# A change to a kernel

A Trainium2 kernel in raw Bass. Each change is traced through the code before it is run; then its result is given, and at the end why.

## The inputs

From the reference program:

~~~python
D_MODEL = 1024
BATCH = 1
SEQ = 512
DEPTH = 2
N_BRANCHES = 4
BRANCH_WIDTH = D_MODEL // 4
HEAD_DIM = 64
N_HEADS = BRANCH_WIDTH // HEAD_DIM
HGRN_CHUNK = 64
IDX_HEADS = 8
IDX_DIM = 32
TOPK_MAX = 256
Q_BLOCK = 128
ROPE_THETA = 10000.0
RWKV_W_LORA = 32
RWKV_A_LORA = 32
RWKV_V_LORA = 32
RWKV_G_LORA = 64
RWKV_COLS = 3 * BRANCH_WIDTH + RWKV_W_LORA + RWKV_A_LORA + RWKV_G_LORA
D_FF = 4 * D_MODEL
NORM_EPS = 1e-6
RWKV_GN_EPS = 64e-5
MASK_VALUE = -1e30
COL_SIZES = (
    BRANCH_WIDTH, BRANCH_WIDTH, BRANCH_WIDTH, BRANCH_WIDTH,
    BRANCH_WIDTH, BRANCH_WIDTH, BRANCH_WIDTH,
    IDX_HEADS * IDX_DIM, IDX_DIM, IDX_HEADS,
    RWKV_COLS,
    BRANCH_WIDTH, BRANCH_WIDTH, BRANCH_WIDTH, N_HEADS,
    N_BRANCHES * D_MODEL,
)
IN_COLS = sum(COL_SIZES)
kernel_name = 'hybrid_gated_hgrn2_dsa_rwkv7_fox'
F32 = jnp.float32
_drawn_inputs = setup_inputs
def setup_inputs(seed: int = 0) -> dict:
    key = jax.random.key(seed)
    ks = jax.random.split(key, 32)
    W = BRANCH_WIDTH
    def nrm(k, shape, scale):
        return scale * jax.random.normal(k, shape, F32)
    def gain(k, n):
        return 1.0 + nrm(k, (DEPTH, n), 0.02)
    return {
        'x': nrm(ks[0], (BATCH, SEQ, D_MODEL), 1.0),
        'norm_mix_pre': gain(ks[1], D_MODEL),
        'norm_mix_post': gain(ks[2], D_MODEL),
        'norm_mlp_pre': gain(ks[3], D_MODEL),
        'norm_mlp_post': gain(ks[4], D_MODEL),
        'w_in': nrm(ks[5], (DEPTH, D_MODEL, IN_COLS), D_MODEL ** -0.5),
        'w_branch': nrm(ks[6], (DEPTH, N_BRANCHES, W, D_MODEL), W ** -0.5),
        'w_out': nrm(ks[7], (DEPTH, D_MODEL, D_MODEL), D_MODEL ** -0.5),
        'hgrn_lb_logits': nrm(ks[8], (DEPTH, W), 1.0),
        'hgrn_norm_w': gain(ks[9], HEAD_DIM),
        'fox_f_bias': 2.0 + nrm(ks[10], (DEPTH, N_HEADS), 0.5),
        'rwkv_mu': jax.random.uniform(ks[11], (DEPTH, RWKV_COLS), F32),
        'rwkv_w0': -3.0 + nrm(ks[12], (DEPTH, W), 1.0),
        'rwkv_w2': nrm(ks[13], (DEPTH, RWKV_W_LORA, W), 0.5 * RWKV_W_LORA ** -0.5),
        'rwkv_a0': nrm(ks[14], (DEPTH, W), 0.5),
        'rwkv_a2': nrm(ks[15], (DEPTH, RWKV_A_LORA, W), RWKV_A_LORA ** -0.5),
        'rwkv_g2': nrm(ks[16], (DEPTH, RWKV_G_LORA, W), RWKV_G_LORA ** -0.5),
        'rwkv_k_k': 0.85 + nrm(ks[17], (DEPTH, W), 0.05),
        'rwkv_k_a': 1.0 + nrm(ks[18], (DEPTH, W), 0.05),
        'rwkv_r_k': nrm(ks[19], (DEPTH, N_HEADS, HEAD_DIM), 0.1),
        'rwkv_ln_w': gain(ks[20], W),
        'rwkv_ln_b': nrm(ks[21], (DEPTH, W), 0.02),
        'rwkv_v0': nrm(ks[22], (DEPTH - 1, W), 0.5),
        'rwkv_v1': nrm(ks[23], (DEPTH - 1, W, RWKV_V_LORA), W ** -0.5),
        'rwkv_v2': nrm(ks[24], (DEPTH - 1, RWKV_V_LORA, W), RWKV_V_LORA ** -0.5),
        'w_up': nrm(ks[25], (DEPTH, D_MODEL, D_FF), D_MODEL ** -0.5),
        'w_down': nrm(ks[26], (DEPTH, D_FF, D_MODEL), D_FF ** -0.5),
    }
def setup_inputs(seed=0):
    import zlib
    import numpy as np
    out = dict(_drawn_inputs(seed))
    spreads = {}
    factors = {'norm_mlp_pre': 2.72,
     'norm_mlp_post': 2.907,
     'hgrn_norm_w': 13.517,
     'rwkv_ln_w': 19.107,
     'rwkv_ln_b': 18.539,
     'norm_mix_post': 2.749,
     'fox_f_bias': 5.521,
     'rwkv_r_k': 4.058}
    for name, (base, spread) in spreads.items():
        noise = np.random.default_rng([zlib.crc32(name.encode()), seed]).standard_normal(out[name].shape)
        drawn = base * np.exp(spread * noise) if base else spread * noise
        out[name] = jnp.asarray(drawn.astype(out[name].dtype))
    for name, factor in factors.items():
        out[name] = (out[name] * factor).astype(out[name].dtype)
    return out
~~~

## The kernel

This version passes the check below. Parts that the changes do not touch are left out, as marked.

~~~python
import numpy as np
import concourse.bass as bass
from concourse import mybir
from contextlib import ExitStack
LAYERS, T, D = 2, 512, 1024
P = 128
KT = D // P
W = D // 4
HD = 64
H = W // HD
NT = T // P
FT = W // P
IH, IDIM, TOPK = 8, 32, min(256, T // 4)
QUARTERS = 4
# ... lines 15 to 40 left out
DENSE = [(name, i) + UNIT[name] for name, i0, i1 in ORDER for i in range(i0, i1)]
MLP0 = len(DENSE)
BANK0 = -MLP0 % 4
INDEX = {(n, i): k for k, (n, i, _, _) in enumerate(DENSE)}
TAKEN_BY = {e: [sum(x[3] == e for x in DENSE[:k + 1]) for k in range(MLP0)] for e in ("act", "dve")}
ACT0, DVE0 = TAKEN_BY["act"][-1], TAKEN_BY["dve"][-1]
UNITS = MLP0 + 16 * QUARTERS
# ... lines 48 to 68 left out
SLOT = [slot_of(c) for c in range(CHUNKS)]
# ... lines 70 to 83 left out
def schedule():
    reach, taken, gated = {}, {}, {}
    at = 0
    def place(key, steps, limit):
        nonlocal at
        at = max(at, min(at + steps, END[INDEX[limit]]))
        reach[key], taken[key], gated[key] = at, at - TAKE_LAG, at - GATE_LAG
# ... lines 91 to 93 left out
        at = max(at, end)
# ... lines 95 to 97 left out
    for lv in range(8):
# ... lines 99 to 114 left out
    for i in range(16):
        for n in range(2):
            place(("b_att", i, n), FILL["b_att"][n][i % 2], ("gate1", 3))
            taken[("b_att", i, n)] = held
    all_of("C", ("gate1", 3))
# ... lines 120 to 133 stand in the diff
    for i in range(4):
        place(("d_prep", i), FILL["d_prep"][i], ("gate3", 3))
    taken[("d_prep", 3)] = at
    held = at
    for i in range(16):
        for n in range(2):
            place(("d_att", i, n), FILL["d_att"][n], ("gate3", 3))
            taken[("d_att", i, n)] = held
    all_of("branches", ("branch3", KT - 1))
    all_of("rest", ("out", KT - 1))
# ... lines 144 to 150 stand in the diff
for name, n in (("pre", 8), ("post", 8), ("mpre", 8), ("mpost", 8), ("hgw", 1), ("lb0", 2), ("lb1", 2),
                ("foxb", 1), ("mu", 7), ("w0", 2), ("a0", 2), ("kk", 2), ("ka", 2), ("rk", 2), ("lnw", 2),
# ... lines 153 to 156 left out
PAR = NPAR + 256 + 64 + 256
# ... lines 158 to 164 left out
LEVELS = [2 ** i for i in range(7)]
def constants():
# ... lines 167 to 172 left out
    def rot(dim):
        half, r = dim // 2, j % dim
# ... lines 175 to 204 left out
    def at(self, layer, k):
        return self.handle, layer * self.per_layer + k
    def up(self, times=1):
        self.count += times
        return self.handle, 1
def trunk_kernel(nc, x_in, wproj, wmerge, wrest, par_in, con_in, mask_in, rope_in, out):
# ... lines 211 to 213 left out
    MUL, ADD, SUB = ALU.mult, ALU.add, ALU.subtract
    ctx = ExitStack()
    with ctx:
        def sb(name, shape, dt=f32):
            return ctx.enter_context(nc.sbuf_tensor(name, shape, dt))
# ... lines 219 to 226 left out
        def signal(name, per_layer):
            signals.append(Signal(ctx.enter_context(nc.semaphore(name)), name, per_layer))
            return signals[-1]
        x = sb("x", [P, KT, T])
        hn = [sb(f"hn_{n}", [P, KT, T], f32r) for n in ("hi", "lo")]
        y0 = nc.sbuf_base
# ... lines 233 to 244 left out
        slab = sb("slab", [P, 20, FT * T])
        assert nc.sbuf_base == slab0 + 20 * FT * T * 4
        wx = [nc.alloc_sbuf_tensor_at(f"wx_{n}", [P, 2, CH], dt, offset=slab0 + i * FT * T * 4)
              for n, dt, i in (("hi", f32r, 4), ("lo", f32r, 6), ("raw", f32, 6))]
# ... lines 249 to 254 stand in the diff
        xsq = mix
        u = [nc.alloc_sbuf_tensor_at(f"u_{n}", [P, KT, T], f32r, offset=slab0 + (8 + 4 * i) * FT * T * 4)
             for i, n in enumerate(("hi", "lo"))]
# ... lines 258 to 260 left out
        msk = sb("msk", [P, 2 * len(LEVELS) * P], u8)
        par = sb("par", [P, PAR])
        tmp = sb("tmp", [P, 4, T])
        rstd = sb("rstd", [P, T])
        small = sb("small", [P, T])
        iw = sb("iw", [P, NT, IH])
        st = sb("st", [P, FT, HD])
        lb = sb("lb", [P, 2, FT])
        col = sb("col", [P, 8, 8])
# ... lines 270 to 272 left out
        ps = [ctx.enter_context(nc.psum_tensor(f"bank{i}", [P, 512], f32)) for i in range(8)]
        def S(i, half=None):
            v = slab[:, i, :].rearrange("p (t n) -> p t n", t=FT)
            return v if half is None else v[:, half, :]
        def C(name, lo=0, hi=P, n=P):
            return con[lo:hi, CC[name]:CC[name] + n]
        def pcol(name, i=0, lo=0, hi=P):
            return par[lo:hi, PC[name] + i:PC[name] + i + 1]
# ... lines 281 to 303 stand in the diff
        v2w = par[0:32, NPAR + 320:NPAR + 576]
        once = ctx.enter_context(nc.semaphore("tables_loaded"))
# ... lines 306 to 314 left out
        carrier = ctx.enter_context(nc.semaphore("wait_carrier"))
# ... lines 316 to 320 left out
        dense_done = signal("dense_done", UNITS)
        w_hi_done = signal("weights_hi_ready", CHUNKS)
        w_split = signal("weights_split", CHUNKS)
        act_took = signal("act_took_dense", ACT0)
# ... lines 325 to 331 stand in the diff
        o_sq = signal("out_squared", KT + 4)
        d_sq = signal("down_squared", KT + 4)
# ... lines 334 to 413 left out
        c_til = signal("c_operands_ready", 1)
        c_tr = signal("c_transposed", 6)
# ... lines 416 to 427 stand in the diff
        c_uu = signal("c_solution_taken", NT)
        c_y = signal("c_outputs_ready", NT)
        c_yu = signal("c_outputs_taken", NT)
        c_s = signal("c_state_update_ready", NT)
        c_st = signal("c_state_ready", NT + 1)
        c_sum = signal("c_state_summed", NT)
# ... lines 434 to 519 left out
        def _(pe):
# ... lines 521 to 523 left out
            for L in layers():
# ... lines 525 to 547 left out
                def dense(place_):
                    for s_ in range(step[0], REACH[place_]):
                        d = sum(e <= s_ for e in END)
                        name, i, kind, _ = DENSE[d]
                        k = s_ - (END[d - 1] if d else 0)
                        c = CHUNK_OF[d]
                        src = u if name in RAW or name == "out" else hn
                        if k == 0:
                            begin(d)
                        if name == "bs":
                            pe.wait_ge(*h_norm.at(L, k + 1))
                        o_ = bank(d)
                        if kind == "tm":
                            tt = 2 * i + k // 4
                            pair = SLOT[c - i]
                            for k_ in (2 * (k % 4), 2 * (k % 4) + 1):
                                ins = product3(o_[:, (tt % 2) * W:(tt % 2 + 1) * W].rearrange("p (a n) -> p a n", a=2),
                                               [h[:, k_, tt * P:(tt + 1) * P] for h in src],
                                               [w[:, pair:pair + 2, k_ * P:(k_ + 1) * P] for w in wsp], k_ == 0, k_ == KT - 1)
                        elif kind == "br":
                            ins = product3(o_[:, :], weights(c, i % 4 * FT + k), [v[:, int(name[-1]) % 2, k, :] for v in y],
                                           k == 0, k == FT - 1)
                        else:
                            ins = product3(o_[:, :], weights(c, k), [v[:, k, :] for v in src], k == 0, k == KT - 1)
                        if s_ + 1 == END[d]:
                            ins.then_inc(*dense_done.up())
                    step[0] = REACH[place_]
# ... lines 575 to 668 left out
                def lora_out(i_, b):
                    lo = i_ // FT * 32
# ... lines 671 to 683 left out
                k_ = S(1)
                for lv in range(8):
                    dense(("a_level", lv))
                    pe.wait_ge(*a_ops.at(L, lv + 1))
                    for pair in (0, 2):
                        if lv:
                            pe.wait_ge(*a_sc_used.at(L, (lv - 1) * NT + pair + 2))
                        for i in range(4):
                            c, t = pair + i // 2, i % 2
                            cs = slice(c * P, (c + 1) * P)
                            for b in (pair, pair + 1):
                                lo = (b % 2) * HD
# ... lines 696 to 719 left out
                for c in range(NT):
# ... lines 721 to 724 left out
                    for t in range(FT):
                        for h in (2 * t, 2 * t + 1):
                            lo = (h % 2) * HD
# ... lines 728 to 733 left out
                    for h in range(H):
                        lo, t = (h % 2) * HD, h // 2
# ... lines 736 to 763 left out
                for b in range(1, NT):
                    for t in range(2):
                        if n_ix:
                            pe.wait_ge(*b_relu.at(L, n_ix))
                        for j in range(4):
                            lo = j * IDIM
# ... lines 770 to 795 left out
                for t in range(FT):
                    pe.wait_ge(*c_sq.at(L, t + 1))
                    mm(ps[4 + t][:, :], C("blk"), S(5, t), start=True, stop=True).then_inc(*c_ss.up())
                dense(("c_prep", 0))
                for t in range(FT):
# ... lines 801 to 803 left out
                    mm(ps[6 + t][:, :], C("blk"), S(0, t), start=True, stop=True).then_inc(*c_ss.up())
# ... lines 805 to 807 left out
                for src in (8, 5, 14):
                    for half in range(2):
                        if n_tr >= 4:
                            pe.wait_ge(*(c_trv if n_tr % 2 else c_tru).at(L, 1))
                        for cc in range(2):
                            for t in range(FT):
                                ins = pe.transpose(ps[4 + (n_tr + 2) % 4][:, cc * 256 + t * P:cc * 256 + (t + 1) * P],
                                                   S(src)[:, t, (2 * half + cc) * P:(2 * half + cc + 1) * P], C("ident"))
                        ins.then_inc(*c_tr.up())
                        n_tr += 1
                pe.wait_ge(*c_tru.at(L, 2))
# ... lines 819 to 928 stand in the diff
                dense(("c_norm", 0))
                for t in range(FT):
                    pe.wait_ge(*c_csq.at(L, t + 1))
                    if t == 0:
                        pe.wait_ge(*c_st.at(L, NT + 1))
                    mm(ps[6 + t][:, :], C("blk"), S(5, t), start=True, stop=True).then_inc(*c_var.up())
# ... lines 935 to 950 left out
                pe.wait_ge(*act_took.at(L, TAKEN_BY["act"][INDEX[("dv", 1)]]))
# ... lines 952 to 958 left out
                for k in range(KT):
# ... lines 960 to 964 left out
                    for m in range(2):
                        ins = out_rows_of(m, k)
                        if k == KT - 1:
                            ins.then_inc(*dense_done.up())
                for m in (2, 3):
# ... lines 970 to 972 left out
                    ins.then_inc(*dense_done.up())
# ... lines 974 to 1021 left out
                last = QUARTERS - 1
# ... lines 1023 to 1041 left out
        def _(act):
            fn = act.activation
            def link(ins, sig=act_step):
                ins.then_inc(*sig.up())
                act.wait_ge(*sig.at(L, sig.count))
# ... lines 1047 to 1075 left out
            for L in layers():
# ... lines 1077 to 1111 left out
                def take(place_):
                    take_steps(TAKEN_TO[place_], REACH[place_] - TAKE_LAG)
# ... lines 1114 to 1292 left out
                if L:
                    act.wait_ge(*c_vh.at(0, 1))
                    fn(S(11, 0)[0:32, :], ps[5][0:32, :], ACT.Copy).then_inc(*c_vhc.up())
# ... lines 1296 to 1316 left out
                fn(col[:, 3, :], col[:, 4, :], ACT.Exp, scale=-fade).then_inc(*c_exd.up())
# ... lines 1318 to 1320 left out
                take(("c_prep", 0))
                tmf = [slab[:, i, :] for i in (1, 2, 4)]
                for n_tr in (0, 2, 4):
# ... lines 1324 to 1347 stand in the diff
                    fn(rhs_[:, :, 1, :], ps[4][:, 0:P].rearrange("p (t v) -> p t v", v=HD), ACT.Copy).then_inc(*c_bu.up())
                    take(("c_out", c, 0))
                    act.wait_ge(*c_u.at(L, c + 1))
                    fn(R_[:, 256:512], ps[5][:, 0:256], ACT.Copy).then_inc(*c_uu.up())
                    take(("c_out", c, 1))
# ... lines 1353 to 1359 stand in the diff
                    fn(S(5, t), S(3, t), ACT.Square).then_inc(*c_csq.up())
                take(("c_norm", 1))
# ... lines 1362 to 1370 left out
                fn(s5, s5, ACT.Ln, bias=C("ones", SM_F, SM_F + H, 1)).then_inc(*d_ln.up())
                take(("d_prep", 0))
                for h in range(H):
                    act.wait_ge(*d_bc.at(L, h + 1))
                    fn(S(14 + h // 2, h % 2), ps[4 + h][:, :], ACT.Copy).then_inc(*d_bcu.up())
# ... lines 1376 to 1380 left out
                def out_taken(m, n=None):
                    cols = slice(0, T) if n is None else HALF[n]
                    act.wait_ge(*(out_half.at(L, m - 3) if n == 0 else dense_done.at(L, outs + m + 1)))
                    if n == 0 and m > 4:
                        act.wait_ge(*added.at(L, m - 4))
                    b_ = ps[(4 + m) % 8][:, cols]
                    if n == 0:
                        fn(mix[:, m, cols], b_, ACT.Copy)
                    fn(tmp[:, m % 4, cols] if m else rstd[:, :], b_, ACT.Square).then_inc(*o_sq.up())
                    if n != 0:
                        fn(mix[:, m, cols], b_, ACT.Copy).then_inc(*act_took.up())
# ... lines 1392 to 1395 left out
                for m in range(4, KT):
                    act.wait_ge(*merged.at(L, 2 * KT + m + 1))
                    fn(u[0][:, m, :], acc[:, m, :], ACT.Copy).then_inc(*m_hi.up())
# ... lines 1399 to 1457 left out
                last = QUARTERS - 1
# ... lines 1459 to 1489 left out
        def _(pool):
            pool.memset(v1st[:, :, :], 0.0).then_inc(cleared, 1)
            for L in layers():
                def lo_pieces(s_):
                    for n in range(4):
                        cs = slice(n * W, (n + 1) * W)
# ... lines 1496 to 1540 left out
        def _(dve):
            tt, ts, stt = dve.tensor_tensor, dve.tensor_scalar, dve.scalar_tensor_tensor
            def link(ins, sig=dve_step):
                ins.then_inc(*sig.up())
                dve.wait_ge(*sig.at(L, sig.count))
# ... lines 1546 to 1565 left out
            dve.tensor_copy(ident_r, C("ident"))
# ... lines 1567 to 1572 left out
            for L in layers():
                def carry_wait():
                    dve.sem_inc(carrier, 1)
# ... lines 1576 to 1609 left out
                def gated(place_):
                    gated_to(GATED_TO[place_])
# ... lines 1612 to 1832 left out
                def top_k(masked, probs):
                    top = {1: col[:, 0, :], 2: col[:, 3, :], 3: col[:, 4, :]}
# ... lines 1835 to 1864 left out
                for t in range(FT):
                    carry_wait()
# ... lines 1867 to 1902 left out
                for t in range(FT):
                    tt(S(0, t), ps[6 + t][:, :], S(14, t), MUL)
# ... lines 1905 to 1964 stand in the diff
                link(ins, c_cen)
                dve.wait_ge(*c_var.at(L, 2))
# ... lines 1967 to 1980 left out
                dve.wait_ge(*dense_done.at(L, INDEX[("branch0", KT - 1)] + 1))
# ... lines 1982 to 1989 left out
                carry_wait()
# ... lines 1991 to 2007 left out
                def gather(total, n, k, sig):
                    return tt(total[:, HALF[n]], total[:, HALF[n]], tmp[:, k, HALF[n]], ADD).then_inc(*sig.up())
# ... lines 2010 to 2080 left out
def pack_weights(inputs):
# ... lines 2082 to 2086 left out
    for l in range(LAYERS):
# ... lines 2088 to 2096 left out
        for n in range(4):
            for i in range(KT):
                cs = slice(P * i, P * (i + 1))
# ... lines 2100 to 2105 left out
def pack_params(inputs):
    par = np.zeros((LAYERS, P, PAR), np.float32)
# ... lines 2108 to 2135 left out
    con, msk, rope = constants()
# ... lines 2137 to 2146 left out
~~~

## The check

Each version is built for the chip and then run in the instruction-level simulator with its race detector on. The run must end, and the outputs must be finite and agree with the reference within bounds. A version can fail by a data race, a semaphore race, a deadlock, NaN or inf, wrong values, a read of memory that it has not written, or a refusal by the build. The simulator fills memory that was never written with NaN and refuses most reads of bytes that still belong to an earlier tile. The race detector takes semaphore waits and drains, with what follows from them, as order. Queue order serves between TensorE's matmuls and transposes, except in the row-tile case below; on another engine it does not order a compute instruction's write after an earlier compute instruction's read, whatever the distance. It also counts as data races, when nothing orders them, two engines on one PSUM bank and 32-partition quadrant, reads included; two matmuls from different row tiles of one tiling mode into one bank and quadrant; and two Pool instructions in which different Q7 cores both read or both write the same 16 partitions, the cores being counted from each operand's start partition. A wait on an engine's compute instruction covers its earlier compute instructions. Most reads of SBUF or PSUM bytes last written under another tensor's name are refused, padding included.

## Change 1, to the kernel above

~~~diff
--- before.py
+++ after.py
@@ -120,14 +120,15 @@
     place("c_start", FILL["c_start"], ("gate2", 2))
     for i in range(2):
         place(("c_prep", i), FILL["c_prep"][i], ("gate2", 2))
-    for c in range(NT):
+    for g in range(NT // 2):
         for n in range(2):
-            place(("c_mask", c, n), FILL["c_mask"][n], ("gate2", 2))
+            place(("c_mask", g, n), FILL["c_mask"][n], ("gate2", 2))
         for lv in range(1, 7):
             for n in range(2):
-                place(("c_level", c, lv, n), FILL["c_level"][n], ("gate2", 2))
-        for i in range(3):
-            place(("c_out", c, i), FILL["c_out"][i], ("gate2", 2))
+                place(("c_level", g, lv, n), FILL["c_level"][n], ("gate2", 2))
+        for c in (2 * g, 2 * g + 1):
+            for i in range(4 - c % 2):
+                place(("c_out", c, i), FILL["c_out"][c % 2][i], ("gate2", 2))
     for i in range(2):
         place(("c_norm", i), FILL["c_norm"], ("dv", 1))
     all_of("D", ("gate2", 3))
@@ -144,7 +145,7 @@
     return reach, taken, gated
 TAKE_LAG, GATE_LAG = 4, 2
 FILL = {"a_level": (8, 8, 8, 8, 8, 8, 8, 8), "a_keys": 2, "a_chunk": 2, "a_norm": 4, "b_rope": (8, 4, 4, 3, 3, 3, 3), "b_ix": 1, "b_topk": (5, 6),
-        "b_att": ((1, 1), (1, 0)), "c_start": 4, "c_prep": (16, 13), "c_mask": (1, 3), "c_level": (1, 1), "c_out": (1, 1, 0), "c_norm": 4,
+        "b_att": ((1, 1), (1, 0)), "c_start": 4, "c_prep": (16, 13), "c_mask": (2, 3), "c_level": (2, 2), "c_out": ((1, 1, 2, 2), (1, 1, 0)), "c_norm": 4,
         "d_prep": (20, 10, 5, 5), "d_att": (1, 1)}
 REACH, TAKEN_TO, GATED_TO = schedule()
 PC, _n = {}, 0
@@ -249,6 +250,7 @@
         wy = [nc.alloc_sbuf_tensor_at(f"wy_{n}", [P, 2, CH], dt, offset=y0 + i * 2 * FT * T * 4)
               for n, dt, i in (("hi", f32r, 0), ("lo", f32r, 1), ("raw", f32, 1))]
         extra = (wx, wy)
+        y_f = nc.alloc_sbuf_tensor_at("y_f32", [P, 4, FT * T], f32, offset=y0)
         acc = slab[:, 16:20, :].rearrange("p a (t n) -> p (a t) n", n=T)
         mix = slab[:, 0:4, :].rearrange("p a (t n) -> p (a t) n", n=T)
         cum = [nc.alloc_sbuf_tensor_at(f"cum_{n}", [P, T], f32r, offset=slab0 + (4 * FT + i) * T * 4) for i, n in enumerate(("hi", "lo"))]
@@ -281,23 +283,27 @@
         def gain_col(name, m):
             return npre[:, m:m + 1] if name == "npre" else pcol(name, m)
         def heads(ap):
-            return ap.rearrange("p (h t) -> p h t", h=H)
+            return ap.rearrange("p (h t) -> p h t", t=P)
         def over_heads(ap):
             return ap[:, None, :].to_broadcast([P, H, P])
+        def over_pair(ap):
+            return ap[:, None, :].to_broadcast([P, 2 * H, P])
         def halves(ap, n, half):
             return ap.rearrange("p (b two n) -> p b two n", two=2, n=n)[:, :, half, :]
         def packed(ap, n):
             return ap.rearrange("p (b n) -> p b n", n=n)
-        def level_half(side, k, n, half):
+        def level_half(side, k, n, half, nh=H):
             m = (side * len(LEVELS) + k) * P
             v = halves(msk[:, m:m + P], n, half)
-            return v[:, None, :, :].to_broadcast([P, H, P // (2 * n), n])
+            return v[:, None, :, :].to_broadcast([P, nh, P // (2 * n), n])
         def level(side, k):
             m = (side * len(LEVELS) + k) * P
             return over_heads(msk[:, m:m + P])
         def half(i):
             return slab[:, i // 2, (i % 2) * T:(i % 2 + 1) * T]
-        c_halves = [half(i) for i in (24, 25, 26, 27, 28, 29, 31, 18, 19)]
+        c_lt = [half(24), rstd[:, :]]
+        c_halves = [half(25), half(26), half(27), slab[:, 14, :], y_f[:, 0, :], half(31)]
+        c_pps = [slab[:, 9, :], y_f[:, 2, :]]
         c_pairs = [slab[:, 12, :], slab[:, 13, :]]
         lora = par[:, NPAR:NPAR + 256]
         v1w = par[:, NPAR + 256:NPAR + 320].rearrange("p (t n) -> p t n", t=FT)
@@ -325,7 +331,7 @@
         dve_took = signal("dve_took_dense", DVE0 + 16 * QUARTERS)
         relu_done = signal("relu_ready", 8 * QUARTERS)
         hid_hi = signal("hidden_hi_ready", 8 * QUARTERS)
-        dve_step = signal("dve_step", 192)
+        dve_step = signal("dve_step", 182)
         act_step = signal("act_step", 9)
         in_sq = signal("entry_squared", 2 * KT)
         entry_added = signal("entry_squares_added", 1)
@@ -416,12 +422,12 @@
         c_tru = signal("c_transposes_taken_even", 3)
         c_trv = signal("c_transposes_taken_odd", 3)
         c_m = signal("c_pairwise_ready", 6 * NT)
-        c_mu = signal("c_pairwise_masked", 6 * NT)
-        c_x1 = signal("c_inverse_started", NT)
-        c_pp = signal("c_level_product_ready", 6 * NT)
-        c_ppu = signal("c_level_product_masked", 6 * NT)
-        c_xx = signal("c_level_inverse_ready", 11 * NT)
-        c_xxu = signal("c_level_inverse_taken", 11 * NT)
+        c_mu = signal("c_pairwise_masked", 7 * NT)
+        c_x1 = signal("c_inverse_started", NT // 2)
+        c_pp = signal("c_level_product_ready", 6 * NT // 2)
+        c_ppu = signal("c_level_product_masked", 6 * NT // 2)
+        c_xx = signal("c_level_inverse_ready", 11 * NT // 2)
+        c_xxu = signal("c_level_inverse_taken", 11 * NT // 2)
         c_b = signal("c_rhs_ready", NT)
         c_bu = signal("c_rhs_taken", NT)
         c_u = signal("c_solution_ready", NT)
@@ -819,110 +825,136 @@
                 pe.wait_ge(*c_trv.at(L, 2))
                 RT, AA, KK, BB = S(6), S(7), S(8), S(5)
                 tm = [slab[:, i, :].rearrange("p (c n) -> p c n", c=NT) for i in (1, 2, 4)]
-                LTm, MTm, RBm, RKm, X_, XT_, R_, *PPs = c_halves
-                for c in range(NT):
+                MTm, RBm, RKm, X_, XT_, R_ = c_halves
+                def pairwise(c, a_, b_, banks, col0, last=True):
                     cs = slice(c * P, (c + 1) * P)
-                    for i, ops in ((0, ((BB, AA), (KK, AA))), (2, ((BB, RT), (KK, RT))), (4, ((AA, BB),))):
-                        if i == 2:
-                            dense(("c_mask", c, 0))
-                            if c:
-                                pe.wait_ge(*c_yu.at(L, c))
-                                pe.wait_ge(*c_sum.at(L, c))
-                            else:
-                                pe.wait_ge(*c_tru.at(L, 3))
-                                pe.wait_ge(*c_trv.at(L, 3))
-                        if i == 4:
-                            pe.wait_ge(*c_mu.at(L, 6 * c + 2))
-                        for m, (a_, b_) in enumerate(ops):
-                            for t in range(FT):
-                                for side in range(2):
-                                    lo = side * HD
-                                    ins = mm(ps[4 + (i + side) % 4][:, (m * 2 + t) * P:(m * 2 + t + 1) * P],
-                                             a_[lo:lo + HD, t, cs], b_[lo:lo + HD, t, cs], start=True, stop=True)
-                                    if m == len(ops) - 1 and t == FT - 1:
-                                        ins.then_inc(*c_m.up())
-                    dense(("c_mask", c, 1))
-                    pe.wait_ge(*c_mu.at(L, 6 * c + 6))
-                    pe.wait_ge(*c_x1.at(L, c + 1))
+                    for t in range(FT):
+                        for side in range(2):
+                            lo = side * HD
+                            ins = mm(banks[side][:, col0 + t * P:col0 + (t + 1) * P],
+                                     a_[lo:lo + HD, t, cs], b_[lo:lo + HD, t, cs], start=True, stop=True)
+                            if last and t == FT - 1:
+                                ins.then_inc(*c_m.up())
+                for g in range(NT // 2):
+                    c0, c1 = 2 * g, 2 * g + 1
+                    pairwise(c0, BB, AA, (ps[4], ps[5]), 0, False)
+                    pairwise(c0, KK, AA, (ps[4], ps[5]), 256)
+                    dense(("c_mask", g, 0))
+                    if g:
+                        pe.wait_ge(*c_yu.at(L, c0))
+                        pe.wait_ge(*c_sum.at(L, c0))
+                    else:
+                        pe.wait_ge(*c_tru.at(L, 3))
+                        pe.wait_ge(*c_trv.at(L, 3))
+                    pairwise(c0, BB, RT, (ps[6], ps[7]), 0, False)
+                    pairwise(c0, KK, RT, (ps[6], ps[7]), 256)
+                    pe.wait_ge(*c_mu.at(L, 14 * g + 2))
+                    pairwise(c1, BB, AA, (ps[4], ps[5]), 0)
+                    pe.wait_ge(*c_mu.at(L, 14 * g + 4))
+                    pairwise(c0, AA, BB, (ps[6], ps[7]), 0, False)
+                    pairwise(c1, AA, BB, (ps[6], ps[7]), 256)
+                    dense(("c_mask", g, 1))
+                    pe.wait_ge(*c_mu.at(L, 14 * g + 8))
+                    pe.wait_ge(*c_x1.at(L, g + 1))
                     for lv in range(1, 6):
                         if lv > 1:
-                            pe.wait_ge(*c_xxu.at(L, 11 * c + 2 * (lv - 1)))
+                            pe.wait_ge(*c_xxu.at(L, 11 * g + 2 * (lv - 1) - 1))
                         n = LEVELS[lv]
                         def level_product(bank_, stat, mov, side, blocks_=range(2)):
-                            for h in range(H):
+                            for h in range(2 * H):
                                 for r in blocks_:
                                     rs = slice(r * HD, (r + 1) * HD)
                                     cs_ = slice(h * P + r * HD, h * P + (r + 1) * HD)
                                     o_ = bank_[rs, h * HD + r * HD // 2:h * HD + (r + 1) * HD // 2]
-                                    ins = mm(packed(o_, n), stat[rs, cs_], halves(mov[rs, cs_], n, side), start=True, stop=True)
+                                    ins = mm(packed(o_, n), stat(h, rs, r), halves(mov[rs, cs_], n, side), start=True, stop=True)
                             return ins
+                        def lower(h, rs, r):
+                            return c_lt[h // H][rs, h % H * P + r * HD:h % H * P + (r + 1) * HD]
+                        def of(mat):
+                            return lambda h, rs, r: mat[rs, h * P + r * HD:h * P + (r + 1) * HD]
                         pe.sem_inc(carrier, 1)
-                        level_product(ps[4], LTm, X_, 0).then_inc(*c_pp.up())
-                        dense(("c_level", c, lv, 0))
-                        pe.wait_ge(*c_ppu.at(L, 6 * c + lv))
-                        PP = PPs[lv % 2]
+                        level_product(ps[4], lower, X_, 0).then_inc(*c_pp.up())
+                        dense(("c_level", g, lv, 0))
+                        pe.wait_ge(*c_ppu.at(L, 6 * g + lv))
+                        if lv > 1:
+                            pe.wait_ge(*c_xxu.at(L, 11 * g + 2 * (lv - 1)))
+                        PP = c_pps[lv % 2]
                         pe.sem_inc(carrier, 1)
-                        level_product(ps[5], XT_, PP, 0, range(2 if lv < 5 else 1)).then_inc(*c_xx.up())
-                        level_product(ps[6], PP, XT_, 1).then_inc(*c_xx.up())
-                        dense(("c_level", c, lv, 1))
+                        level_product(ps[5], of(XT_), PP, 0, range(2 if lv < 5 else 1)).then_inc(*c_xx.up())
+                        level_product(ps[6], of(PP), XT_, 1).then_inc(*c_xx.up())
+                        dense(("c_level", g, lv, 1))
                     top, low = slice(0, HD), slice(HD, P)
-                    pe.wait_ge(*c_xxu.at(L, 11 * c + 10))
+                    pe.wait_ge(*c_xxu.at(L, 11 * g + 9))
                     pe.sem_inc(carrier, 1)
-                    for h in range(H):
-                        h1, h2, hh = h * P, h * P + HD, slice(h * HD, (h + 1) * HD)
-                        ins = mm(ps[4][low, hh], LTm[top, h2:h2 + HD], X_[top, h1:h1 + HD], start=True, stop=True)
+                    for h in range(2 * H):
+                        h1, hh = h * P, slice(h * HD, (h + 1) * HD)
+                        ins = mm(ps[4][low, hh], c_lt[h // H][top, h % H * P + HD:h % H * P + P], X_[top, h1:h1 + HD], start=True, stop=True)
                     ins.then_inc(*c_pp.up())
-                    dense(("c_level", c, 6, 0))
-                    pe.wait_ge(*c_ppu.at(L, 6 * c + 6))
+                    dense(("c_level", g, 6, 0))
+                    pe.wait_ge(*c_ppu.at(L, 6 * g + 6))
+                    pe.wait_ge(*c_xxu.at(L, 11 * g + 10))
                     pe.sem_inc(carrier, 1)
-                    for h in range(H):
+                    for h in range(2 * H):
                         h2, hh = h * P + HD, slice(h * HD, (h + 1) * HD)
-                        ins = mm(ps[6][top, hh], PPs[0][low, hh], XT_[low, h2:h2 + HD], start=True, stop=True)
+                        ins = mm(ps[6][top, hh], c_pps[0][low, hh], XT_[low, h2:h2 + HD], start=True, stop=True)
                     ins.then_inc(*c_xx.up())
-                    dense(("c_level", c, 6, 1))
-                    pe.wait_ge(*c_st.at(L, c + 1))
-                    for t in range(FT):
-                        for side in range(2):
-                            lo = side * HD
-                            mm(ps[7 if side == 0 else 4][:, t * HD:(t + 1) * HD], AA[lo:lo + HD, t, cs], st[lo:lo + HD, t, :],
-                               start=True, stop=False)
-                        for side in range(2):
-                            h = 2 * t + side
-                            ins = mm(ps[7 if side == 0 else 4][:, t * HD:(t + 1) * HD], MTm[:, h * P:(h + 1) * P],
-                                     tm[2][:, c, h * HD:(h + 1) * HD], start=False, stop=True)
-                    ins.then_inc(*c_b.up())
-                    dense(("c_out", c, 0))
-                    pe.wait_ge(*c_bu.at(L, c + 1))
-                    pe.wait_ge(*c_xxu.at(L, 11 * c + 11))
-                    for h in range(H):
-                        hs = slice(h * HD, (h + 1) * HD)
-                        ins = mm(ps[5][:, hs], XT_[:, h * P:(h + 1) * P], R_[:, hs], start=True, stop=True)
-                    ins.then_inc(*c_u.up())
-                    dense(("c_out", c, 1))
-                    pe.wait_ge(*c_uu.at(L, c + 1))
-                    pe.sem_inc(carrier, 1)
-                    U_ = R_[:, 256:512]
-                    def pair(t):
-                        for side in range(2):
-                            h = 2 * t + side
-                            yield slice(side * HD, side * HD + HD), slice(h * HD, (h + 1) * HD), slice(h * P, (h + 1) * P)
-                    for t in range(FT):
-                        ts_ = slice(t * P, (t + 1) * P)
-                        for ls, hs, hp in pair(t):
-                            mm(ps[6][ls, ts_], st[ls, t, :], RT[ls, t, cs], start=True, stop=False)
-                        for ls, hs, hp in pair(t):
-                            mm(ps[6][ls, ts_], U_[:, hs], RBm[:, hp], start=False, stop=False)
-                        for ls, hs, hp in pair(t):
-                            ins = mm(ps[6][ls, ts_], tm[2][:, c, hs], RKm[:, hp], start=False, stop=True)
-                    ins.then_inc(*c_y.up())
-                    for t in range(FT):
-                        ts_ = slice(t * HD, (t + 1) * HD)
-                        for ls, hs, hp in pair(t):
-                            mm(ps[7][ls, ts_], tm[1][:, c, hs], U_[:, hs], start=True, stop=False)
-                        for ls, hs, hp in pair(t):
-                            ins = mm(ps[7][ls, ts_], tm[0][:, c, hs], tm[2][:, c, hs], start=False, stop=True)
-                    ins.then_inc(*c_s.up())
-                    dense(("c_out", c, 2))
+                    dense(("c_level", g, 6, 1))
+                    for c in (2 * g, 2 * g + 1):
+                        cs = slice(c * P, (c + 1) * P)
+                        pe.wait_ge(*c_st.at(L, c + 1))
+                        if c % 2:
+                            pe.wait_ge(*c_mu.at(L, 14 * g + 14))
+                        for t in range(FT):
+                            for side in range(2):
+                                lo = side * HD
+                                mm(ps[7 if side == 0 else 4][:, t * HD:(t + 1) * HD], AA[lo:lo + HD, t, cs], st[lo:lo + HD, t, :],
+                                   start=True, stop=False)
+                            for side in range(2):
+                                h = 2 * t + side
+                                ins = mm(ps[7 if side == 0 else 4][:, t * HD:(t + 1) * HD], MTm[:, h * P:(h + 1) * P],
+                                         tm[2][:, c, h * HD:(h + 1) * HD], start=False, stop=True)
+                        ins.then_inc(*c_b.up())
+                        dense(("c_out", c, 0))
+                        pe.wait_ge(*c_bu.at(L, c + 1))
+                        pe.wait_ge(*c_xxu.at(L, 11 * g + 11))
+                        for h in range(H):
+                            hs = slice(h * HD, (h + 1) * HD)
+                            ins = mm(ps[5][:, hs], XT_[:, (c % 2 * H + h) * P:(c % 2 * H + h + 1) * P], R_[:, hs], start=True, stop=True)
+                        ins.then_inc(*c_u.up())
+                        dense(("c_out", c, 1))
+                        pe.wait_ge(*c_uu.at(L, c + 1))
+                        pe.sem_inc(carrier, 1)
+                        U_ = R_[:, 256:512]
+                        def pair(t):
+                            for side in range(2):
+                                h = 2 * t + side
+                                yield slice(side * HD, side * HD + HD), slice(h * HD, (h + 1) * HD), slice(h * P, (h + 1) * P)
+                        for t in range(FT):
+                            ts_ = slice(t * P, (t + 1) * P)
+                            for ls, hs, hp in pair(t):
+                                mm(ps[6][ls, ts_], st[ls, t, :], RT[ls, t, cs], start=True, stop=False)
+                            for ls, hs, hp in pair(t):
+                                mm(ps[6][ls, ts_], U_[:, hs], RBm[:, hp], start=False, stop=False)
+                            for ls, hs, hp in pair(t):
+                                ins = mm(ps[6][ls, ts_], tm[2][:, c, hs], RKm[:, hp], start=False, stop=True)
+                        ins.then_inc(*c_y.up())
+                        for t in range(FT):
+                            ts_ = slice(t * HD, (t + 1) * HD)
+                            for ls, hs, hp in pair(t):
+                                mm(ps[7][ls, ts_], tm[1][:, c, hs], U_[:, hs], start=True, stop=False)
+                            for ls, hs, hp in pair(t):
+                                ins = mm(ps[7][ls, ts_], tm[0][:, c, hs], tm[2][:, c, hs], start=False, stop=True)
+                        ins.then_inc(*c_s.up())
+                        if c % 2 == 0:
+                            pairwise(c + 1, KK, AA, (ps[4], ps[5]), 0, False)
+                            pairwise(c + 1, BB, RT, (ps[4], ps[5]), 256)
+                            dense(("c_out", c, 2))
+                            pe.wait_ge(*c_yu.at(L, c + 1))
+                            pe.wait_ge(*c_sum.at(L, c + 1))
+                            pairwise(c + 1, KK, RT, (ps[6], ps[7]), 0)
+                            dense(("c_out", c, 3))
+                        else:
+                            dense(("c_out", c, 2))
                 pe.wait_ge(*c_yu.at(L, NT))
                 for t in range(FT):
                     mm(ps[4 + t][:, :], C("blk"), S(3, t), start=True, stop=True).then_inc(*c_mean.up())
@@ -1324,24 +1356,26 @@
                     act.wait_ge(*c_tr.at(L, n_tr + 1))
                     fn(tmf[n_tr // 2][:, 0:T], ps[4 + (n_tr + 2) % 4][:, :], ACT.Copy).then_inc(*c_tru.up())
                 take(("c_prep", 1))
-                X_, XT_, R_ = c_halves[4:7]
+                X_, XT_, R_ = c_halves[3:6]
                 for c in range(NT):
-                    take(("c_mask", c, 1))
-                    for k_ in range(11):
-                        act.wait_ge(*c_xx.at(L, 11 * c + k_ + 1))
+                    g = c // 2
+                    if c % 2 == 0:
+                        take(("c_mask", g, 1))
+                    for k_ in range(11) if c % 2 == 0 else ():
+                        act.wait_ge(*c_xx.at(L, 11 * g + k_ + 1))
                         n = LEVELS[k_ // 2 + 1]
                         tgt, bk, side = (X_, 5, 0) if k_ % 2 == 0 and k_ < 10 else (XT_, 6, 1)
                         if k_ == 10:
-                            ins = fn(heads(XT_)[0:HD, :, HD:P], ps[6][0:HD, 0:256].rearrange("p (h n) -> p h n", h=H), ACT.Copy)
+                            ins = fn(heads(XT_)[0:HD, :, HD:P], ps[6][0:HD, :].rearrange("p (h n) -> p h n", h=2 * H), ACT.Copy)
                         else:
                             for r in range(1 if k_ == 8 else 2):
                                 rs = slice(r * HD, (r + 1) * HD)
-                                into = tgt[rs, :].rearrange("p (h r b two n) -> p h r b two n", r=2, two=2, h=H, n=n)[:, :, r, :, side, :]
-                                from_ = ps[bk][rs, 0:256].rearrange("p (h r b n) -> p h r b n", r=2, h=H, n=n)[:, :, r, :, :]
+                                into = tgt[rs, :].rearrange("p (h r b two n) -> p h r b two n", r=2, two=2, h=2 * H, n=n)[:, :, r, :, side, :]
+                                from_ = ps[bk][rs, :].rearrange("p (h r b n) -> p h r b n", r=2, h=2 * H, n=n)[:, :, r, :, :]
                                 ins = fn(into, from_, ACT.Copy)
                         ins.then_inc(*c_xxu.up())
                         if k_ % 2 or k_ == 10:
-                            take(("c_level", c, k_ // 2 + 1, 1))
+                            take(("c_level", g, k_ // 2 + 1, 1))
                     act.wait_ge(*c_b.at(L, c + 1))
                     rhs_ = R_[:, 0:256].rearrange("p (t two v) -> p t two v", two=2, v=HD)
                     fn(rhs_[:, :, 0, :], ps[7][:, 0:P].rearrange("p (t v) -> p t v", v=HD), ACT.Copy)
@@ -1353,7 +1387,7 @@
                     act.wait_ge(*c_y.at(L, c + 1))
                     fn(S(3)[:, :, c * P:(c + 1) * P], ps[6][:, 0:256].rearrange("p (t n) -> p t n", t=FT), ACT.Copy)\
                         .then_inc(*c_yu.up())
-                    take(("c_out", c, 2))
+                    take(("c_out", c, 3 - c % 2))
                 take(("c_norm", 0))
                 act.wait_ge(*c_cen.at(L, 1))
                 for t in range(FT):
@@ -1905,60 +1939,82 @@
                 link(tt(slab[:, 8, :], slab[:, 8, :], slab[:, 13, :], MUL), c_til)
                 link(dve.memset(st[:, :, :], 0.0), c_st)
                 gated(("c_prep", 1))
-                LTm, MTm, RBm, RKm, X_, XT_, R_, *PPs = c_halves
+                X_, XT_ = c_halves[3:5]
                 for n_tr in (1, 3, 5):
                     dve.wait_ge(*c_tr.at(L, n_tr + 1))
                     dve.tensor_copy(slab[:, (1, 2, 4)[n_tr // 2], T:2 * T], ps[4 + (n_tr + 2) % 4][:, :]).then_inc(*c_trv.up())
-                dve.tensor_copy(heads(X_), over_heads(C("ident")))
-                dve.tensor_copy(heads(XT_), over_heads(C("ident")))
-                link(dve.tensor_copy(heads(PPs[1]), over_heads(C("ident"))))
-                for c in range(NT):
-                    def by_parity(ap, par):
-                        return ap.rearrange("p (t two n) -> p t two n", two=2, n=P)[:, :, par, :]
-                    gated(("c_mask", c, 0))
-                    for i in range(6):
-                        dve.wait_ge(*c_m.at(L, 6 * c + i + 1))
-                        if i < 4:
-                            pair = c_pairs[i // 2].rearrange("p (m t two n) -> p m t two n", m=2, two=2, n=P)
-                            mask = C("slt" if i < 2 else "sle")[:, None, None, :].to_broadcast([P, 2, FT, P])
-                            ins = tt(pair[:, :, :, i % 2, :], ps[4 + i][:, :].rearrange("p (m t n) -> p m t n", m=2, n=P),
-                                     mask, MUL)
-                        else:
-                            carry_wait()
-                            m0 = len(LEVELS) * P
-                            ins = dve.copy_predicated(by_parity(X_, i % 2), msk[:, m0:m0 + P][:, None, :].to_broadcast([P, FT, P]),
-                                                      ps[i][:, 0:256].rearrange("p (t n) -> p t n", n=P))
-                        ins.then_inc(*c_mu.up())
-                        if i == 3:
-                            dve.wait_ge(*c_mu.at(L, 6 * c + 2))
-                            carry_wait()
-                            dve.copy_predicated(heads(XT_), level(0, 0), heads(LTm)).then_inc(*c_x1.up())
+                dve.wait_ge(*dense_done.at(L, INDEX[("branch0", KT - 1)] + 1))
+                dve.tensor_copy(heads(X_), over_pair(C("ident")))
+                dve.tensor_copy(heads(XT_), over_pair(C("ident")))
+                link(dve.tensor_copy(heads(c_pps[1]), over_pair(C("ident"))))
+                def by_parity(ap, par):
+                    return ap.rearrange("p (t two n) -> p t two n", two=2, n=P)[:, :, par, :]
+                def mask_pairs(pairs, side, bank_, name):
+                    pair = pairs.rearrange("p (m t two n) -> p m t two n", m=2, two=2, n=P)
+                    mask = C(name)[:, None, None, :].to_broadcast([P, 2, FT, P])
+                    tt(pair[:, :, :, side, :], bank_[:, :].rearrange("p (m t n) -> p m t n", m=2, n=P), mask, MUL).then_inc(*c_mu.up())
+                def mask_one(into, side, bank_, col0, name):
+                    mask = C(name)[:, None, :].to_broadcast([P, FT, P])
+                    tt(by_parity(into, side), bank_[:, col0:col0 + 256].rearrange("p (t n) -> p t n", n=P), mask, MUL).then_inc(*c_mu.up())
+                for g in range(NT // 2):
+                    gated(("c_mask", g, 0))
+                    for side in range(2):
+                        dve.wait_ge(*c_m.at(L, 12 * g + side + 1))
+                        mask_pairs(c_pairs[0], side, ps[4 + side], "slt")
+                    for side in range(2):
+                        dve.wait_ge(*c_m.at(L, 12 * g + side + 3))
+                        mask_pairs(c_pairs[1], side, ps[6 + side], "sle")
+                    for side in range(2):
+                        dve.wait_ge(*c_m.at(L, 12 * g + side + 5))
+                        mask_one(c_lt[1], side, ps[4 + side], 0, "slt")
+                    for side in range(2):
+                        dve.wait_ge(*c_m.at(L, 12 * g + side + 7))
+                        carry_wait()
+                        m0 = len(LEVELS) * P
+                        dve.copy_predicated(by_parity(X_, side), msk[:, m0:m0 + P][:, None, :].to_broadcast([P, 2 * FT, P]),
+                                            ps[6 + side][:, :].rearrange("p (t n) -> p t n", n=P)).then_inc(*c_mu.up())
+                    dve.wait_ge(*c_mu.at(L, 14 * g + 6))
+                    for k_ in range(2):
+                        carry_wait()
+                        ins = dve.copy_predicated(heads(XT_[:, k_ * T:(k_ + 1) * T]), level(0, 0), heads(c_lt[k_]))
+                    ins.then_inc(*c_x1.up())
                     for lv in range(1, 7):
-                        dve.wait_ge(*c_pp.at(L, 6 * c + lv))
+                        dve.wait_ge(*c_pp.at(L, 6 * g + lv))
                         if lv == 6:
-                            dve.tensor_copy(PPs[0][HD:P, 0:256], ps[4][HD:P, 0:256]).then_inc(*c_ppu.up())
+                            dve.tensor_copy(c_pps[0][HD:P, 0:512], ps[4][HD:P, :]).then_inc(*c_ppu.up())
                         else:
                             carry_wait()
                             n = LEVELS[lv]
-                            dve.copy_predicated(halves(PPs[lv % 2], n, 0).rearrange("p (h b) n -> p h b n", h=H),
-                                                level_half(1, lv, n, 0), packed(ps[4][:, 0:256], n)
-                                                .rearrange("p (h b) n -> p h b n", h=H)).then_inc(*c_ppu.up())
+                            dve.copy_predicated(halves(c_pps[lv % 2], n, 0).rearrange("p (h b) n -> p h b n", h=2 * H),
+                                                level_half(1, lv, n, 0, 2 * H), packed(ps[4][:, :], n)
+                                                .rearrange("p (h b) n -> p h b n", h=2 * H)).then_inc(*c_ppu.up())
                         if lv != 5:
-                            link(dve.tensor_copy(heads(PPs[(lv + 1) % 2]), over_heads(C("ident"))))
-                        gated(("c_level", c, lv, 1))
-                    gated(("c_out", c, 1))
-                    if c + 1 < NT:
-                        dve.tensor_copy(heads(X_), over_heads(C("ident")))
-                        dve.wait_ge(*c_u.at(L, c + 1))
-                        dve.tensor_copy(heads(XT_), over_heads(C("ident")))
-                    dve.wait_ge(*c_s.at(L, c + 1))
-                    for t in range(FT):
-                        ins = tt(st[:, t, :], st[:, t, :], ps[7][:, t * HD:(t + 1) * HD], ADD)
-                    link(ins, c_sum)
-                    for t in range(FT):
-                        ins = ts(st[:, t, :], st[:, t, :], col[:, 3, t * NT + c:t * NT + c + 1], None, MUL)
-                    link(ins, c_st)
-                    gated(("c_out", c, 2))
+                            link(dve.tensor_copy(heads(c_pps[(lv + 1) % 2]), over_pair(C("ident"))))
+                        gated(("c_level", g, lv, 1))
+                    for c in (2 * g, 2 * g + 1):
+                        gated(("c_out", c, 1))
+                        if c == 1:
+                            dve.tensor_copy(heads(X_), over_pair(C("ident")))
+                            dve.wait_ge(*c_u.at(L, c + 1))
+                            dve.tensor_copy(heads(XT_), over_pair(C("ident")))
+                        dve.wait_ge(*c_s.at(L, c + 1))
+                        for t in range(FT):
+                            ins = tt(st[:, t, :], st[:, t, :], ps[7][:, t * HD:(t + 1) * HD], ADD)
+                        link(ins, c_sum)
+                        for t in range(FT):
+                            ins = ts(st[:, t, :], st[:, t, :], col[:, 3, t * NT + c:t * NT + c + 1], None, MUL)
+                        link(ins, c_st)
+                        gated(("c_out", c, 2))
+                        if c % 2 == 0:
+                            for side in range(2):
+                                dve.wait_ge(*c_m.at(L, 12 * g + side + 9))
+                                mask_one(c_halves[0], side, ps[4 + side], 0, "slt")
+                            for side in range(2):
+                                mask_one(c_halves[1], side, ps[4 + side], 256, "sle")
+                            for side in range(2):
+                                dve.wait_ge(*c_m.at(L, 12 * g + side + 11))
+                                mask_one(c_halves[2], side, ps[6 + side], 0, "sle")
+                            gated(("c_out", c, 3))
                 dve.wait_ge(*c_mean.at(L, 2))
                 for t in range(FT):
                     ins = stt(S(3, t), ps[4 + t][:, :], -1.0 / HD, S(3, t), MUL, ADD)
~~~

### Trace

1. Hunks in order.
 - `schedule`: keys `c_mask`, `c_level` go per pair g; `c_out` has 4 entries for even c, 3 for odd.
 - `FILL`: new step counts.
 - `y_f`: f32 alias over the y area at `y0`.
 - Helpers: `heads` by width, `over_pair`, `level_half(nh)`; `c_lt`, `c_halves`, `c_pps` replace the old halves. New places are `rstd` and `y_f[:,0]`, `y_f[:,2]`.
 - Signals: `dve_step` 182, `c_mu` 7*NT, and `c_x1`, `c_pp`, `c_ppu`, `c_xx`, `c_xxu` for NT//2 pairs.
 - PE: pairwise products, levels over 8 heads, outputs per chunk, in banks 4 to 7.
 - ACT: 11 copies per pair, then per-chunk outputs.
 - DVE: new masks, idents, levels, state; an early wait on branch0.

2. Schedule keys. Even c defines `c_out` 0..3 from `(1, 1, 2, 2)`, odd c 0..2 from `(1, 1, 0)`. ACT asks for `("c_out", c, 3 - c % 2)`: 3 for c=0, 2 for c=1. DVE asks for 3 only under `c % 2 == 0`. All keys exist. Per pair 5+24+6+2 = 37 steps, so 74 against 72 before; each place is capped by its limit unit.

3. Does `dve_step` agree? The default `link` in the level loop ran 5 times (lv != 5) for 4 chunks, 20; now for 2 pairs, 10. 192-10 = 182. Agrees.

4. Count `c_m` per pair: only calls with `last` increment, twice each. They are c0 KK·AA (1,2), c0 KK·RT (3,4), c1 BB·AA (5,6), AA·BB (7,8), c1 BB·RT (9,10), c1 KK·RT (11,12). Total 24 = 6*NT. The DVE offsets +1, +3, +5, +7, +9, +11 with `side` match. `c_mu`: 2+2+2+2, then three further pairs, 14 per g, 28 = 7*NT. PE waits at +2, +4, +8, +14 fit.

5. Banks in the mask stage, g=0. Transposes used banks 6,7,4,5,6,7. PE had `c_tru`/`c_trv` at 2 (banks 4,5 free) and waits for 3 before banks 6,7. c1's BB·AA into banks 4,5 waits for `14 * g + 2`, after both mask reads; AA·BB into 6,7 waits for +4. Each `side` has its own bank, so row tiles 0 and 64 never meet in one. For g=1, banks 4,5 were last read by ACT for c=1, covered by `c_bu` and `c_uu` at 2; 6,7 wait for `c_yu` and `c_sum` at 2. Closed.

6. Layout. `c_pairs[0]` is slab 12: m=0 gives half(24) = `c_lt[0]`, m=1 gives half(25) = MTm. `c_pairs[1]` is RBm, RKm in halves 26, 27. `c_lt[1]` is `rstd`, 512 wide, filled by `mask_one` with t=2, two parities. `by_parity(X_, side)` has four t entries: columns 0..255 of the bank are c0 heads, 256..511 c1 heads, matching mask `[P, 2 * FT, P]`. `heads(XT_[:, k_ * T:(k_ + 1) * T])` is four heads against `c_lt[k_]`.

7. Is `c_lt[1]` visible to that copy? `dve.wait_ge(*c_mu.at(L, 14 * g + 6))` covers the six writes, and PE waits for `c_x1` at g+1 before reading XT_. Yes.

8. Level shapes. `h` runs to 8; the output slice is `h*64 + r*32`, so the last is 480:512, one full bank. lv=5, n=32: `packed` is one block, `halves` of 64 columns one block. DVE's `packed(ps[4][:, :], n)` has 512/n blocks, 64/n per head, equal to the mask's P/(2n). ACT's `(h r b n)` with h=8 is 512. lv=6: `c_pps[0][HD:P, 0:512]` is read as `c_pps[0][low, hh]`, last 448:512. k_=10: `heads(XT_)[0:HD, :, HD:P]` is 8 x 64, as is bank 6.

9. Waits were loosened: is lv=2 unsafe? It now starts at `11 * g + 2 * (lv - 1) - 1` = 1, the X copy. That product reads X_ and `c_lt`, not XT_, and writes bank 4, already freed by `c_ppu` 1. Before XT_ is read or banks 5,6 are rewritten, PE waits for 2. At lv=5 the values are 7 and 8; the top stage waits for 9, then 10; U for 11. ACT rewrites X_ only after `c_xx`, which follows PE's reading of X_, and XT_ only after the second `c_xx`. Closed.

10. `c_pps` reuse: DVE at lv writes ident into the other buffer, read by PE at lv-1. DVE has waited for `c_pp` at lv, and a wait on PE covers earlier matmuls. At lv=6, `c_pps[0]` was last read at lv=4; `c_pps[1]` gets ident for g=1's lv=1. Good.

11. Between chunks, c=0: pairwise KK·AA and BB·RT of chunk 1 go into banks 4,5 after `c_bu` and `c_uu` at 1. KK·RT goes into 6,7 after `c_yu` and `c_sum` at 1. DVE overwrites MTm and RBm only after `c_m` 9, which comes after PE's B and Y matmuls; RKm after 11. Chunk 1's B writes banks 7 and 4 only after `c_mu` 14. The row-tile change in banks 4 and 7 also passes that wait.

12. X_ and XT_ reset: only at c==1. ACT's last X write (9) precedes PE's `c_pp` 6, which DVE has seen; XT_ waits for `c_u` 2, after ACT's 11 and PE's U. The following `link(ins, c_sum)` covers both writes before g=1's copies. At c=0 XT_ stays, and chunk 1 takes heads 4..7 by `(c % 2 * H + h) * P`.

13. Memory first use. Slab 14 is a transpose source; DVE writes X_ only after `c_tr` 6. Slab 9 held both old PPs. `y_f[:,0]` and `y_f[:,2]` are slot 0 of hi and lo by the same stride as `wy`; branch0 reads slot 0, and DVE waits for its last unit first. Idents fill both whole under the name `y_f` before any read. Branch2's operands go to that slot after the C outputs; the lines that write them are left out. Slot 1, which holds branch1's operands, is untouched.

14. Can the early branch0 wait deadlock? PE stops at `c_mu` 2 having issued dense work to `("c_mask", 0, 0)`. Branch0 must lie below that reach. `ORDER` and the end of `all_of` are left out, so this is undecided on the printed lines; C starts after `("gate1", 3)`, and the name order would put branch0 earlier.

15. Deadlock through the dense banks: ACT takes after `c_xx`, which PE increments before the second dense part. At a level's start S, ACT has taken to S-4; the first part enters S..S+2 and needs units four back, at most S-6 for the two-step units. In `c_out` 2, ACT's `c_yu` comes before its take of 3, and DVE's `c_sum` before `gated` of 2. No cycle.

16. `rstd` in C: other uses between are left out; in the printed lines its next writer is `out_taken`, far later.

17. Forecast: a pass. No printed line fails. The riskiest access is the ident write into `y_f` over branch0's operands, closed by `dve.wait_ge(*dense_done.at(L, INDEX[("branch0", KT - 1)] + 1))`; what remains is that wait's place in the hidden order, and hidden `rstd` uses.

Verdict before the run: it passes the check (chance of passing: 77 in 100).

### Result

The version passed the check. It also gave the right result on a Trainium2 chip.

## Why change 1 passed

A near version failed with a data race:

~~~text
PsumBankConflict: PSUM bank conflict (core 0): Activation READ(bank6) and the earlier PE WRITE(bank6) both use PSUM bank 6, partitions 0-31, and nothing orders them: the earlier instruction is PE instruction #1966 and engine Activation is only synchronized with PE instructions through #1951.
Prior Instruction I-3159 :  PE Matmult out=[dt.float32@bank6_set+256:[[512, 128], [1, 128]]] in=[dt.float32@slab_set+7296:[[20480, 64], [1, 128]], dt.float32@slab_set+8320:[[20480, 64], [1, 128]]] start_tensor_calc=True stop_tensor_calc=True tile_size=(64, 128) tile_position=(0, 0) 
[cut]
~~~

From that version to this one (the hunks that bear on the fault; 13 others are left out):

~~~diff
--- before.py
+++ after.py
@@ -946,8 +947,10 @@
                         ins.then_inc(*c_s.up())
                         if c % 2 == 0:
+                            pairwise(c + 1, KK, AA, (ps[4], ps[5]), 0, False)
+                            pairwise(c + 1, BB, RT, (ps[4], ps[5]), 256)
                             dense(("c_out", c, 2))
-                            pairwise(c + 1, KK, AA, (ps[6], ps[7]), 256)
-                            for ops_ in ((BB, 0), (KK, 256)):
-                                pairwise(c + 1, ops_[0], RT, (ps[4], ps[5]), ops_[1], ops_[1] > 0)
+                            pe.wait_ge(*c_yu.at(L, c + 1))
+                            pe.wait_ge(*c_sum.at(L, c + 1))
+                            pairwise(c + 1, KK, RT, (ps[6], ps[7]), 0)
                             dense(("c_out", c, 3))
                         else:
~~~

The most fragile place is where chunk 1's pairwise products are issued at the end of chunk 0. ACT is still copying chunk 0's outputs from `ps[6][:, 0:256]`, and DVE is adding the state update from `ps[7]`.

In the passing version KK·AA and BB·RT go to `(ps[4], ps[5])`, whose ACT readers PE has already awaited through `c_bu` and `c_uu`. KK·RT enters `(ps[6], ps[7])` only after `pe.wait_ge(*c_yu.at(L, c + 1))` and `pe.wait_ge(*c_sum.at(L, c + 1))`.

The near version issued `pairwise(c + 1, KK, AA, (ps[6], ps[7]), 256)` with neither wait. Its message names a PE write at `bank6_set+256`, 64 rows at position (0, 0), with operands at slab 7 and slab 8, column 128: AA and KK of chunk 1. The ACT read is likely the copy into `S(3)` after `c_y`. ACT is ordered only through PE #1951, and eight state matmuls alone separate `c_y` from `c_s`, so #1966 falls after that order.

Columns 0:256 and 256:512 are disjoint, but the deciding rule is per bank and quadrant, reads included. It comes from the message and from the Trainium skill's PSUM page, which reports a hardware error for such pairs. The near version on a chip: not run.

The trace in hindsight. The forecast was right. Step 11 decided it: it put KK·RT "into 6,7 after `c_yu` and `c_sum` at 1", the exact order the near version lacked. The last step ranked the `y_f` write as riskier; the near run shows only the bank hazard.

Steps 14 and 16 rested on left-out lines: the place of the branch0 wait in `ORDER`, and other uses of `rstd`. Step 15 also used the unseen bank rotation. The pass settles these for this build and run: no deadlock and no refused or stale read arose.

To carry over. When matmuls for the next chunk are moved ahead of the current chunk's evacuation, check for each PSUM bank that PE waits for every ACT and DVE reader of that bank, even when the column ranges are disjoint.
